# A change to a kernel

A Trainium2 kernel in raw Bass. Each change is traced through the code before it is run; then its result is given, and at the end why.

## The inputs

From the reference program:

~~~python
D_MODEL = 1024
BATCH = 1
SEQ = 256
DEPTH = 1
DEC_BATCH = 8
DEC_SEQ = 4
PAST_LEN = 2048
PAGE_SIZE = 128
D_MIX = D_MODEL
SSD_WIDTH = D_MIX // 2
SSD_HEAD_DIM = 64
SSD_HEADS = SSD_WIDTH // SSD_HEAD_DIM
SSD_GROUPS = 2
HEADS_PER_GROUP = SSD_HEADS // SSD_GROUPS
D_STATE = 128
CONV_W = 4
CONV_DIM = SSD_WIDTH + 2 * SSD_GROUPS * D_STATE
SSD_CHUNK = 128
MLP_WIDTH = D_MIX - SSD_WIDTH
MLP_HEADS = 8
MLP_HEAD_DIM = MLP_WIDTH // MLP_HEADS
MLP_CHUNK = 128
IN_DIM = SSD_WIDTH + CONV_DIM + SSD_HEADS + 2 * MLP_WIDTH
N_EXPERTS = 32
TOP_K = 4
D_FF = D_MODEL
SWIGLU_LIMIT = 7.0
SWIGLU_ALPHA = 1.702
MOE_BLOCK = 128
PLE_DIM = 256
EPS = 1e-6
kernel_name = "hymba_ssd_chunkmlp_moe_step"
~~~

The reference program's inputs, by name, type and shape:

~~~text
x_prompt: float32 [1, 256, 1024]
x_sample: float32 [8, 4, 1024]
state_ssm: float32 [1, 8, 8, 64, 128]
state_conv: float32 [1, 8, 3, 1024]
p_prompt: float32 [1, 1, 256, 256]
p_sample: float32 [1, 8, 4, 256]
norm_mix_g: float32 [1, 1024]
w_in: float32 [1, 1024, 2568]
conv_w: float32 [1, 4, 1024]
conv_b: float32 [1, 1024]
dt_bias: float32 [1, 8]
a_log: float32 [1, 8]
d_skip: float32 [1, 8]
ssd_norm_g: float32 [1, 512]
v_norm_g: float32 [1, 512]
v_norm_b: float32 [1, 512]
w_spatial: float32 [1, 8, 128, 128]
b_spatial: float32 [1, 8, 128]
mlp_out_g: float32 [1, 512]
w_out: float32 [1, 1024, 1024]
norm_moe_g: float32 [1, 1024]
w_router: float32 [1, 1024, 32]
b_router: float32 [1, 32]
w_up: float32 [1, 32, 1024, 2048]
b_up: float32 [1, 32, 2048]
w_down: float32 [1, 32, 1024, 1024]
b_down: float32 [1, 32, 1024]
norm_ple_g: float32 [1, 1024]
w_ple_gate: float32 [1, 1024, 1024]
w_ple_proj: float32 [1, 256, 1024]
norm_final_g: float32 [1024]
~~~

## The kernel

This version passes the check below. Parts that the changes do not touch are left out, as marked.

~~~python
from contextlib import ExitStack
import concourse.bass as bass
from concourse import mybir
ALU = mybir.AluOpType
ACT = mybir.ActivationFunctionType
AX_X = mybir.AxisListType.X
F32 = mybir.dt.float32
BF16 = mybir.dt.bfloat16
I32 = mybir.dt.int32
P = 128
D = 1024
KD = D // P
T_PROMPT, B_S, L_S = 256, 8, 4
T_S = B_S * L_S
T = T_PROMPT + T_S
ROWS = [128, 128, T_S]
TOK = [slice(0, 128), slice(128, 256), slice(256, T)]
NCH = 3
ORDER = (2, 0, 1)
SSD, HEADS, HD, GROUPS, HPG, N_ST = 512, 8, 64, 2, 4, 128
CONV = 1024
MLP, MHEADS, MHD = 512, 8, 64
NE, TOPK, FF = 32, 4, 1024
PLE = 256
CAP = 64
PASSES = -(-T // CAP)
NCOL = PASSES * NE + 2
# ... lines 28 to 30 left out
def plan_psum():
    both = [(c, hf) for c in range(NCH) for hf in range(2)]
    jobs = [("gx", 1, None)]
# ... lines 34 to 43 left out
    jobs += [(("h0T", b), 1, (2, 3, 4, 5)) for b in range(B_S)]
    jobs += [(("st", c), 1, (7, 0)) for c in range(2)]
    jobs += [(("yd", 0), 1, 2), (("yd", 1), 1, 3), ("yo1", 1, 4), (("yd", 2), 1, 5)]
    jobs += [("zuv2", 8, 7)] + [(("ns", 0, t), 4, (2, 3, 4, 5)) for t in range(4)] + [(("v", 0), 1, 6)]
    jobs += [(("ns", 1, t), 4, (0, 1, 2, 3)) for t in range(4)] + [(("v", 1), 1, 7), ("hf", 1, 4)]
    jobs += [(("u", 0), 1, 5), (("u", 1), 1, 6)]
    few = (7, 6, 5)
    jobs += [(("cat", c, 0), 1, (2, 3, 4)) for c in ORDER] + [(("sp", n), 1, few) for n in (2, "a", "b")]
    jobs += [(("wo", 2), 4, 0)] + [(("wo", c, hf), 1, 1 + 2 * c + hf) for c in range(2) for hf in range(2)]
    jobs += [(("cat", c, 1), 1, few) for c in ORDER]
    jobs += [(("mT", 2, 0), 1, 5), (("mT", 2, 1), 1, 6), (("lgT", 2), 1, 7), (("lg", 2), 1, 0)]
    jobs += [(("mT", 0, 0), 1, 1), (("mT", 0, 1), 1, 2), (("lgT", 0), 1, 7), (("lg", 0), 1, 0), (("mT", 1, 0), 1, 5)]
# ... lines 56 to 62 stand in the diff
            place[name] = (list(full), list(free))
            continue
        if not isinstance(bank, int):
# ... lines 66 to 72 left out
def build(nc, I, O):
    PS = plan_psum()
    ctx = ExitStack()
    with ctx:
        def sb(name, shape, dt=F32):
            return ctx.enter_context(nc.sbuf_tensor(name, shape, dt))
        def semaphores(text):
            return {n: ctx.enter_context(nc.semaphore(n)) for n in text.split()}
# ... lines 81 to 84 left out
        ident, upper, strict, ones, negm = (sb(n, [P, P]) for n in ("ident", "upper", "strict", "ones", "negm"))
# ... lines 86 to 105 left out
        npi = sb("npi", [1, 2], I32)
# ... lines 107 to 127 left out
        rdiag, rsb, pbrow = view(6912, NCH, P), view(7296, T), view(7584, 3 * HEADS)[0:1]
# ... lines 129 to 167 left out
        gsel = view(7168, NCH, P)
        aT_flat = aT[:, :, :].rearrange("p k t -> p (k t)")
        xT = aT_flat[:, 0:1024].rearrange("p (x k s) -> p x k s", x=2, k=KD)
        ysb = aT_flat[:, 1024:2048]
        sel = aT_flat[:, 2048:2240].bitcast(BF16).rearrange("p (x c s) -> p x c s", x=2, c=NCH)
        pos_t, gate_t = view(15872, NCH, NCOL), view(16358, NCH, NCOL)
# ... lines 174 to 176 left out
        gselT = view(17620, T)
# ... lines 178 to 196 left out
        w_pg = ring[:, 0:8192].rearrange("p (k n) -> p k n", k=KD)
        N_TILES, UP_TILES, N_BUFS, BODY, MID = 6, 4, 8, 4, 4
        def buf(x, j):
            return (N_TILES * x + j) % N_BUFS
        def nth(q, x, j):
            return (BODY * N_TILES // N_BUFS) * q + (N_TILES * x + j) // N_BUFS + 1
        def tile_of(x, j, n=1):
            r = buf(x, j)
            return ring[:, 4096 * r:4096 * (r + n)] if r < N_TILES else view(7680 + 4096 * (r - N_TILES), 4096 * n)
        def up_cols(x, j, a, hf, n):
            row = tile_of(x, j)[:, 2048 * a:2048 * a + 2048]
            return row.rearrange("p (q h m w) -> p q h m w", h=2, m=2, w=4)[:, :, hf, n, :]
        bank = [ctx.enter_context(nc.psum_tensor(f"bank{b}", [P, 512], F32)) for b in range(8)]
        bup_split = nc.dram_tensor("bup_split", [3, NE, 2 * FF + D], BF16, kind="Internal").ap()
        bank_full = [ctx.enter_context(nc.semaphore(f"bank_full{b}")) for b in range(8)]
        bank_free = [ctx.enter_context(nc.semaphore(f"bank_free{b}")) for b in range(8)]
# ... lines 213 to 219 stand in the diff
            "gm_in pre_ok root_ok xact_ok xdtd_ok xt_full xt_ready y_full y_ok y_out ygs yn_ok yo_ok ysb_ok z_in")
        xbc_in = [ctx.enter_context(nc.semaphore(f"xbc_in{q}")) for q in range(5)]
        x_in = [ctx.enter_context(nc.semaphore(f"x_in{c}")) for c in range(NCH)]
        pw_in = [ctx.enter_context(nc.semaphore(f"pw_in{q}")) for q in range(2)]
        w_full = [ctx.enter_context(nc.semaphore(f"w_full{s}")) for s in range(N_BUFS)]
        s_full = [ctx.enter_context(nc.semaphore(f"s_full{s}")) for s in range(2)]
        s_free = [ctx.enter_context(nc.semaphore(f"s_free{s}")) for s in range(2)]
        SCATTER = [(2, None), (0, 0), (0, 1), (1, 0), (1, 1)]
        S_JOBS = [3, 2]
        S_READS = [4, 2]
        S_BASE = 8
# ... lines 231 to 234 left out
        def stored(eng, name):
            b, _, _, after = PS[name]
            eng.wait_ge(bank_free[b], after)
        def scatter_reads(j):
            return sum(2 if SCATTER[m][0] == 2 else 1 for m in range(j % 2, j + 1, 2))
        def freed(name):
            return bank_free[PS[name][0]]
        PP, PP_BANK = [(2, None), (0, 0), (0, 1), (1, 0), (1, 1)], [3, 5, 6, 7, 0]
# ... lines 243 to 248 stand in the diff
        N_CONST = 9
        CV_ROWS = T_S + (L_S + 3) * B_S
        CH = [(c, hf) for c in range(NCH) for hf in range(2)]
        hs3 = lambda ap: ap.rearrange("p (h d) -> p h d", d=HD)
        def over(ap, shape):
            return ap.unsqueeze(2).to_broadcast(shape)
        block = ctx.enter_context(nc.Block())
        @block.sync
        def _(sp):
# ... lines 258 to 260 left out
            sp.dma_start(h[0:T_S, 2, :], I["x_sample"].rearrange("b s d -> (b s) d")).then_inc(x_in[2], 16)
            w_in = I["w_in"][0].rearrange("(k p) n -> p k n", p=P)
            o = SSD + CONV
            for q, ks in enumerate(XBC_PIECES):
                sp.dma_start(w_xbc[:, ks, :], w_in[:, ks, SSD:o]).then_inc(xbc_in[q], 16)
                if q == 2:
                    with nc.allow_non_contiguous_dma(reason="eight dt columns"):
                        sp.dma_start(w_dt, w_in[:, :, o:o + HEADS]).then_inc(S["dt_in"], 16)
            sp.dma_start(wsp, I["w_spatial"][0].rearrange("h i j -> i h j")).then_inc(S["wsp_in"], 16)
            sp.dma_start(bsn[0:MHEADS, :], I["b_spatial"][0]).then_inc(S["bs_in"], 16)
            sp.dma_start(brow[:, :], I["b_router"][0].partition_broadcast(P)).then_inc(S["brow_in"], 16)
# ... lines 272 to 274 left out
            sp.dma_start(bup_f[:, 512:768], I["b_down"][0].rearrange("e (q n) -> (e q) n", n=256)).then_inc(S["bup_in"], 16)
            sp.dma_start(w_zuv[1], w_in[:, :, o + HEADS:o + HEADS + MLP]).then_inc(S["u_in"], 16)
            sp.dma_start(w_zuv[2], w_in[:, :, o + HEADS + MLP:o + HEADS + 2 * MLP]).then_inc(S["v_in"], 16)
            sp.dma_start(vgb[:, 0, :], I["v_norm_g"][0].partition_broadcast(P)).then_inc(S["vgb_in"], 16)
            sp.dma_start(vgb[:, 1, :], I["v_norm_b"][0].partition_broadcast(P)).then_inc(S["vgb_in"], 16)
            sp.dma_start(wrt[:, :, :], I["w_router"][0].rearrange("(k p) n -> p k n", p=P)).then_inc(S["wrt_in"], 16)
# ... lines 281 to 283 left out
            sp.dma_start(h0, I["state_ssm"][0].rearrange("b h q n -> b (h q) n").rearrange("b (t p) n -> p b t n", p=P))\
              .then_inc(S["h0_in"], 16)
            b, full, _, _ = PS[("xbc", 7)]
            sp.wait_ge(bank_full[b], full)
            sp.dma_start(w_o, I["w_out"][0].rearrange("(k p) n -> p k n", p=P)).then_inc(S["wo_in"], 16)
# ... lines 289 to 295 left out
            def down_rows(ap, j):
                rows = ap.rearrange("(p b) n -> p b n", b=8)
                return rows[:, 4 * j:4 * j + 4, :].rearrange("p b n -> p (b n)")
# ... lines 299 to 332 left out
            def fetch(i, e, x, js=range(N_TILES)):
                for j in js:
                    before, k = (i - 2, j + 4) if j < 2 else (i - 1, j - 2)
                    if k < 3:
                        sp.wait_ge(S["w_used"], 4 * before + k + 2)
                    elif k == 3:
                        sp.wait_ge(S["up_full"], 2 * before + 2)
                    elif k == 4:
                        sp.wait_ge(S["w_used"], 4 * before + 5)
                    else:
                        sp.wait_ge(S["y_full"], before + 2)
                    fetch_tile(e, x, j)
            def fetch_wide(i, e, x, js=(0, 2, 4)):
                for j in js:
                    if j == 0:
                        sp.wait_ge(S["y_full"], i)
                        fetch_pair(e, x, 0)
                    elif j == 2:
                        sp.wait_ge(S["w_used"], 4 * (i - 1) + 3)
                        fetch_pair(e, x, 2)
                    else:
                        sp.wait_ge(S["up_full"], 2 * (i - 1) + 2)
                        fetch_pair(e, x, 4)
            last = NE // BODY - 1
            second = up_rows(I["w_up"][0][1], 2, False).rearrange("p (a n) -> p a n", a=2)
            for a in range(2):
                sp.wait_ge(S["w_used"], a + 1)
                sp.dma_start(tile_of(1, 2)[:, 2048 * a:2048 * a + 2048], second[:, a, :]).then_inc(w_full[buf(1, 2)], 16)
# ... lines 361 to 364 left out
            with sp.Fori(1, last) as q:
                for x in range(BODY):
                    fetch_wide(BODY * q + x, BODY * q + x, x)
            sp.wait_ge(S["npass_ok"], 2)
            n_pass = sp.value_load(npi[0:1, 0:1], min_val=1, max_val=PASSES)
            n_more = sp.value_load(npi[0:1, 1:2], min_val=0, max_val=PASSES - 1)
            with sp.If(n_pass > 1):
                with sp.Fori(0, n_more) as r:
                    for x in range(BODY):
                        fetch_wide(r * NE + BODY * last + x, BODY * last + x, x)
                    with sp.Fori(0, last) as q:
# ... lines 376 to 382 stand in the diff
                sp.dma_start(w_pg[:, 4 * q:4 * q + 4, :], wpg[:, 4 * q:4 * q + 4, :]).then_inc(pw_in[q], 16)
            sp.wait_ge(S["h_ok"], 6)
            sp.dma_start(gfin, I["norm_final_g"].partition_broadcast(P)).then_inc(S["gf_in"], 16)
            ypr = O["y_prompt"].rearrange("a (c p) d -> p (a c) d", p=P)
            for n, c in enumerate(ORDER):
                for hf in ((1,) if c == 1 else (0, 1)):
                    half = slice(512 * hf, 512 * hf + 512)
                    sp.wait_ge(S["yo_ok"], 5 if c == 1 else 2 * n + hf + 1)
                    if c < 2:
                        sp.dma_start(ypr[:, c, half], yout[:, c, half]).then_inc(S["y_out"], 16)
# ... lines 393 to 397 left out
        def _(pool):
# ... lines 399 to 404 left out
            pool.affine_select(out=ident[:, :], in_=ident[:, :], compare_op=ALU.not_equal, fill=1.0,
                               base=0, pattern=[[-1, P]], channel_multiplier=1).then_inc(S["ident_ok"], 1)
# ... lines 407 to 499 left out
            def row_rstd(n):
# ... lines 501 to 507 left out
                for k in range(3):
                    step(pool.tensor_scalar(t, out, v, out, ALU.mult, ALU.mult))
                    last = pool.tensor_scalar(out, t, 1.5, out, ALU.add, ALU.mult)
# ... lines 511 to 525 left out
        def _(pe):
            def open_bank(name):
                b, _, before, _ = PS[name]
# ... lines 529 to 550 left out
            def rows_product(tag, c, w, ks=range(KD), first=True, last=True, src=aT, halves=(0, 1), split=False):
                for hf in ((None,) if c == 2 else halves):
                    name = (tag, 2) if c == 2 else (tag, c, hf)
                    o = open_bank(name) if first else bank[PS[name][0]]
                    sums = 2 if split and c == 2 else 1
                    for k in ks:
                        start, stop = first and k - ks[0] < sums, last and ks[-1] - k < sums
                        for f in ((0, 1) if c == 2 else (hf,)):
                            at = T_S * (2 * (k % sums) + f)
                            out = o[at:at + T_S, :] if c == 2 else o[:, :]
                            mm = pe.matmul(out, src[:, k, TOK[c]], w[:, k, 512 * f:512 * f + 512], start=start, stop=stop)
                    if last:
                        close_bank(name, mm)
                return mm
# ... lines 565 to 589 left out
            pe.wait_ge(S["rdiag_ok"], NCH)
            o = open_bank("rsb")
            for c in range(NCH):
                mm = pe.matmul(o[:, TOK[c]], ones[0:ROWS[c], :], rdiag[0:ROWS[c], c, 0:ROWS[c]], start=True, stop=True)
            close_bank("rsb", mm)
            pe.wait_ge(S["dt_in"], 16)
            o = cleared("dtT")
            for k in range(KD):
# ... lines 598 to 608 stand in the diff
            pe.wait_ge(S["sel8_ok"], 1)
            stored(pe, "dtT")
            o = open_bank("dt")
            for c in range(NCH):
                mm = pe.matmul(o[0:ROWS[c], 8 * c:8 * c + 8], dtT[:, TOK[c]], sel8, start=True, stop=True)
# ... lines 614 to 802 left out
            def out_product(c, hf=None, ks=range(4, 8)):
                if ks[0] == 4 and hf != 1:
                    stored(pe, ("cat", c, 1))
                rows_product("wo", c, w_o, ks, first=False, last=ks[-1] == 7, split=True,
                             halves=(0, 1) if hf is None else (hf,))
# ... lines 808 to 904 left out
            def gather(x):
                for d in range(KD):
                    cols = slice(4 * P * (d // 4) + d % 4, 4 * P * (d // 4 + 1), 4)
                    out = bank[2][:, CAP * d:CAP * d + CAP]
                    pe.matmul(out, mbs[0:96, cols], sel[0:96, x, 2, :], start=True, stop=False)
                    for c in range(2):
                        for t in range(3):
                            mm = pe.matmul(out, mbf[:, c, t, cols], sel[:, x, c, :], start=False,
                                           stop=(c == 1 and t == 2))
                mm.then_inc(S["xt_full"], 1)
            pe.sem_inc(S["y_full"], 1)
            for sem in s_full:
                pe.sem_inc(sem, S_BASE)
# ... lines 918 to 935 stand in the diff
                for j in range(UP_TILES):
                    if first and j == 2:
                        pe.wait_ge(S["xt_ready"], 2)
                    pe.wait_ge(w_full[buf(x, j)], landed(q, x, j))
                    row_first = first and j == 0
                    for n, a in ((0, 0), (1, 0), (0, 1), (1, 1)) if row_first else ((0, 0), (0, 1), (1, 0), (1, 1)):
                        for hf in range(2):
                            mm = pe.matmul(bank[n][CAP * hf:CAP * hf + CAP, :], xT[:, odd, 2 * j + a, :],
# ... lines 944 to 946 left out
                        if j == 3 and a == 1:
                            mm.then_inc(S["up_full"], 1)
                    if j < 3:
                        mm.then_inc(S["w_used"], 1)
                    if add_before and j < 3:
# ... lines 952 to 977 stand in the diff
                              b_down3[:, 512 * hf:512 * hf + 512], start=True, stop=False)
                pe.wait_ge(S["a0_free"], i + 2)
                for k in range(8):
# ... lines 981 to 988 stand in the diff
                                       start=False, stop=(k == 7))
                    if k == 7:
# ... lines 991 to 993 left out
            for x in range(BODY):
                expert(0, x, x == 2, x == 0)
            with pe.Fori(1, MID) as q:
                for x in range(BODY):
                    expert(q, x, x % 2 == 0)
            pe.wait_ge(S["pr_in"], 48)
            pe.wait_ge(S["up_free"], 2 * BODY * MID + 1)
# ... lines 1001 to 1004 left out
            pe.wait_ge(S["a0_free"], BODY * MID + 1)
            pe.wait_ge(S["a1_free"], 3 * PAIRS + 1)
            for j in range(2):
                pe.wait_ge(s_free[j], S_READS[j] * (PAIRS - 1) + S_BASE)
            pe.wait_ge(S["pt_free"], 2)
            for (c, hf), b in zip(PP, PP_BANK):
                for k in range(2):
                    for f in ((0, 1) if c == 2 else (hf,)):
                        out = bank[b][T_S * f:T_S * f + T_S, :] if c == 2 else bank[b][:, :]
                        mm = pe.matmul(out, pT[:, k, TOK[c]], w_pp[:, k, 512 * f:512 * f + 512],
                                       start=(k == 0), stop=(k == 1))
                mm.then_inc(S["pp_full"], 1)
# ... lines 1017 to 1049 stand in the diff
                    mm = pe.matmul(o[:, 0:256], aT[:, k, TOK[1]], w_pg[:, k, 512 + 256 * n:768 + 256 * n],
                                   start=(k == 0), stop=(k == KD - 1))
                close_bank(("pg", 1, 1 + n), mm)
        @block.scalar
        def _(act):
# ... lines 1055 to 1059 left out
            act.dma_start(grow[0:KD, :], I["norm_mix_g"][0].rearrange("(k p) -> k p", p=P)).then_inc(S["g_in"], 16)
            act.dma_start(prow[0:24, :], I["state_conv"][0].rearrange("b k n -> (b k) n")).then_inc(S["par_in"], 16)
            act.dma_start(prow[24:28, :], I["conv_w"][0]).then_inc(S["par_in"], 16)
            act.dma_start(prow[28:29, :], I["conv_b"]).then_inc(S["par_in"], 16)
            act.dma_start(prow[29:30, 0:SSD], I["ssd_norm_g"]).then_inc(S["par_in"], 16)
# ... lines 1065 to 1073 stand in the diff
                act.activation(scratch, src, ACT.Square, accum_out=sums).then_inc(S[sem], 1)
            act.wait_ge(S["vinit"], 1)
            for c in range(NCH):
# ... lines 1077 to 1080 left out
            act.activation(rsb, o[:, 0:T], ACT.Copy).then_inc(freed("rsb"), 1)
            o = filled(act, "dtT")
            act.activation(dtT, o[:, 0:T], ACT.Copy).then_inc(freed("dtT"), 1)
            o = filled(act, "par")
            act.wait_ge(freed("par"), PS["par"][2] + 2)
            act.activation(xps[:, :, 0:3, :],
                           o[:, 0:32 * KD].rearrange("p (k n) -> p k n", k=KD)[:, :, 0:24]
                           .rearrange("p k (b j) -> p k j b", b=B_S), ACT.Copy).then_inc(freed("par"), 1)
# ... lines 1089 to 1092 left out
            def first_tap(t):
                stored(act, ("xbc", t))
                for out, src in zip(conv_out(t), (xp[:, t, 0:T_PROMPT], xps[:, t, 0:L_S, :])):
                    act.activation(out, src, ACT.Identity, bias=pf[:, t, 4:5], scale=pf[:, t, 0:1]).then_inc(S["tap_ok"], 1)
# ... lines 1097 to 1101 left out
            act.activation(aneg, pb[:, HEADS:2 * HEADS], ACT.Exp).then_inc(S["anexp"], 1)
# ... lines 1103 to 1113 left out
            act.activation(eac, acum, ACT.Exp).then_inc(S["eac_ok"], 1)
# ... lines 1115 to 1212 left out
            def half_squares(hf):
                stored(act, ("wo", 1, hf))
                half = slice(512 * hf, 512 * hf + 512)
                squares(rem[:, 1, half], h[:, 1, half], (ss_o, ss_f2)[hf][:, 1:2], "hss", 2 + hf)
            def part(n, k):
# ... lines 1218 to 1223 left out
                else:
                    act.wait_ge(S["r1_ok"], n + 1)
                    r1 = slice(T_S, 2 * T_S) if c == 2 else r
                    act.activation(mbs[r1, :] if c == 2 else mbf[:, c, 1, :], rem[r1, c, :], ACT.Copy).then_inc(S["m2_ok"], 1)
            def logits_out(c):
                o = filled(act, ("lgT", c))
                act.activation(lgs[:, TOK[c]], o[:, 0:ROWS[c]], ACT.Copy).then_inc(freed(("lgT", c)), 1)
            def gate_exp(n):
# ... lines 1232 to 1234 left out
                act.activation(ex[r, c, 0:NE], lgt[r, c, 0:NE], ACT.Exp, bias=top4[r, c, 7:8]).then_inc(S["gex"], 1)
# ... lines 1236 to 1246 left out
            act.activation(aT[:, 0:4, TOK[1]], o[:, :].rearrange("p (k t) -> p k t", k=4), ACT.Copy).then_inc(freed(("mT", 1, 0)), 1)
            act.activation(rs_m[:, 0:1], ss_x[:, 1:2], ACT.Sqrt)
            half_squares(1)
            act.wait_ge(S["hss"], 4)
# ... lines 1251 to 1254 left out
            part(1, 1)
            part(2, 1)
            for n in range(NCH):
# ... lines 1258 to 1283 stand in the diff
                for x in range(BODY):
                    expert(q, x)
            for k in range(2):
                act.wait_ge(S["pt_full"], k + 1)
                act.activation(pT[:, k, :], bank[k][:, 0:T], ACT.Copy).then_inc(S["pt_free"], 1)
            act.wait_ge(S["pp_full"], 5)
            for hf in range(2):
                act.activation(pp[0:T_S, 2, 512 * hf:512 * hf + 512], bank[PP_BANK[0]][T_S * hf:T_S * hf + T_S, :], ACT.Copy)\
# ... lines 1292 to 1303 stand in the diff
            act.wait_ge(S["rs_p_ok"], 1)
            for hf in range(2):
                half = slice(512 * hf, 512 * hf + 512)
                act.wait_ge(S["pg_sum"], hf + 1)
                act.activation(pgs[0:T_S, 2, half], pgs[0:T_S, 2, half], ACT.Sigmoid, scale=rs_p[0:T_S, 2:3])\
                   .then_inc(S["pg_sig"], 1)
            act.wait_ge(S["rs_p_ok"], 2)
            act.wait_ge(S["fss"], 3)
            def gate_0(hf):
                o = filled(act, ("pg", 0, hf))
                act.activation(pgs[:, 0, 512 * hf:512 * hf + 512], o[:, :], ACT.Sigmoid, scale=rs_p[:, 0:1])\
                   .then_inc(freed(("pg", 0, hf)), 1)
            def row_end(n, hf):
                c = ORDER[n]
                r = slice(0, ROWS[c])
                half = slice(512 * hf, 512 * hf + 512)
                act.wait_ge(S["hfin"], 2 * n + hf + 1)
# ... lines 1321 to 1327 left out
            def last_gate(n):
                o = filled(act, ("pg", 1, n))
                piece = PIECES[n]
                act.activation(pgs[:, 1, piece], o[:, 0:piece.stop - piece.start], ACT.Sigmoid, scale=rs_p[:, 1:2])\
                   .then_inc(freed(("pg", 1, n)), 1)
            def last_squares(n):
                act.wait_ge(S["hfin"], 5 + n)
# ... lines 1335 to 1342 left out
            act.wait_ge(S["fin_ss"], 7)
# ... lines 1344 to 1350 left out
        def _(dve):
# ... lines 1352 to 1361 left out
            def rstd(out, sums, total, sem=None):
# ... lines 1363 to 1368 left out
                for n in range(3):
# ... lines 1370 to 1374 left out
                    last = stt(out, t, 1.5, out, ALU.add, ALU.mult)
# ... lines 1376 to 1390 left out
            def turned(tag, g, order):
                for c, hf in order:
                    o = filled(dve, (tag, c, hf))
                    n = ROWS[c]
                    tt(aT[:, 4 * hf:4 * hf + 4, TOK[c]], o[:, 0:4 * n].rearrange("p (k t) -> p k t", k=4),
                       over(pf[:, 4 * hf:4 * hf + 4, g], [P, 4, n]), ALU.mult).then_inc(freed((tag, c, hf)), 1)
# ... lines 1397 to 1416 left out
            def convolve(t):
# ... lines 1418 to 1421 left out
                last = [0, 0]
# ... lines 1423 to 1535 left out
            _, _, before, _ = PS["yos"]
# ... lines 1537 to 1695 left out
            def places(p, cs=slice(0, NCH)):
                return put(ts(pos_t[:, cs, NE * p:NE * p + NE], prk[:, cs, 0:NE], float(-1 - CAP * p), None, ALU.add))
            def choose_bias(x, i):
                dve.tensor_copy(chosen[:, x, :], one_hot[:, bass.ds(i, 1)].to_broadcast([96, CAP])).then_inc(S["oh_ok"], 1)
            def pick(x, i):
                at = pos_t[:, :, bass.ds(i, 1)].to_broadcast([P, NCH, CAP])
                tt(sel[:, x, :, :], iota[:, :].unsqueeze(1).to_broadcast([P, NCH, CAP]), at, ALU.is_equal)\
                    .then_inc(S["sel_ok"], 1)
# ... lines 1704 to 1758 left out
            def gathered(x, n):
                dve.wait_ge(S["xt_full"], n + 1)
                tt(xT[:, x, :, :], bank[2][:, :].rearrange("p (k s) -> p k s", k=KD), over(gmoe[:, :], [P, KD, CAP]),
                   ALU.mult).then_inc(S["xt_ready"], 1)
            dve.wait_ge(S["gm_in"], 32)
            for hf in range(2):
                ks = slice(4 * hf, 4 * hf + 4)
                dve.wait_ge(S["xt_full"], hf + 1)
                tt(xT[:, 0, ks, :], bank[XT0_BANKS[hf]][:, 0:4 * CAP].rearrange("p (k s) -> p k s", k=4),
                   over(gmoe2[:, ks], [P, 4, CAP]), ALU.mult).then_inc(S["xt_ready"], 1)
# ... lines 1769 to 1774 left out
            tt(sel[:, 0, 0:2, :], iota[:, :].unsqueeze(1).to_broadcast([P, 2, CAP]),
               pos_t[:, 0:2, 0:1].to_broadcast([P, 2, CAP]), ALU.is_equal).then_inc(S["sel_ok"], 1)
# ... lines 1777 to 1780 left out
            dve.tensor_copy(npi[:, 1:2], npf[0:1, 5:6]).then_inc(S["npass_ok"], 1)
            dve.tensor_copy(npi[:, 0:1], npf[0:1, 6:7]).then_inc(S["npass_ok"], 1)
            for n, c in enumerate(ORDER):
                r = slice(0, ROWS[c])
                dve.wait_ge(S["gex"], n + 1)
# ... lines 1786 to 1795 left out
            def add_pair(m):
                for j, (c, hf) in enumerate(SCATTER):
                    r = slice(0, ROWS[c])
                    dve.wait_ge(s_full[j % 2], S_JOBS[j % 2] * m + j // 2 + 1 + S_BASE)
                    for n, f in enumerate((hf,) if c < 2 else (0, 1)):
                        part = h[r, c, 512 * f:512 * f + 512]
                        at = T_S * f if c == 2 else 0
# ... lines 1803 to 1815 stand in the diff
                    dve.wait_ge(S["up_full"], 2 * i + 1 + n)
                    cols = bank[n][:, :].rearrange("p (f two) -> p f two", two=2)
                    half = slice(256 * n, 256 * n + 256)
                    ts(sg[:, half], cols[:, :, 0], LIMIT, None, ALU.min).then_inc(S["g_ready"], 1)
                    ts(sl[:, half], cols[:, :, 1], LIMIT, -LIMIT, ALU.min, ALU.max).then_inc(S["up_free"], 1)
                    dve.wait_ge(S["up_free"], 2 * i + 2 + n)
                    stt(sl[:, half], sl[:, half], 1.0, sg[:, half], ALU.add, ALU.mult).then_inc(S["gl_ok"], 1)
# ... lines 1823 to 1831 stand in the diff
                for x in range(BODY):
                    expert(q, x, x % 2 == 0)
            dve.wait_ge(S["pp_full"], 5)
            for c, hf, b in ((0, 0, PP_BANK[1]), (1, 0, PP_BANK[3]), (1, 1, PP_BANK[4])):
# ... lines 1836 to 1853 stand in the diff
            rstd(rs_p[:, 0:2], ss_p[:, 0:2], D, "rs_p_ok")
            def gated(n, halves=(0, 1)):
                c = ORDER[n]
                r = slice(0, ROWS[c])
                for hf in halves:
                    half = slice(512 * hf, 512 * hf + 512)
# ... lines 1860 to 1864 left out
                    tt(h[r, c, half], h[r, c, half], pgs[r, c, half], ALU.add).then_inc(S["hfin"], 1)
            def final(n):
                c = ORDER[n]
                r = slice(0, ROWS[c])
                dve.wait_ge(S["fin_ss"], 2 * n + 2)
                step(tt(ss_f[:, c:c + 1], ss_f[:, c:c + 1], ss_f2[:, c:c + 1], ALU.add))
                rstd(rs_f[:, c:c + 1], ss_f[:, c:c + 1], D)
                for hf in range(2):
                    half = slice(512 * hf, 512 * hf + 512)
# ... lines 1874 to 1876 left out
            for hf in range(2):
                half = slice(512 * hf, 512 * hf + 512)
                dve.tensor_copy(pgs[0:T_S, 2, half], o[T_S * hf:T_S * hf + T_S, :]).then_inc(freed(("pg", 2)), 1)
            for hf in range(2):
                half = slice(512 * hf, 512 * hf + 512)
                dve.wait_ge(freed(("pg", 2)), PS[("pg", 2)][2] + 1 + hf)
# ... lines 1883 to 1886 left out
            dve.wait_ge(S["gf_in"], 16)
# ... lines 1888 to 1937 left out
~~~

## The check

Each version is built for the chip and then run in the instruction-level simulator with its race detector on. The run must end, and the outputs must be finite and agree with the reference within bounds. A version can fail by a data race, a semaphore race, a deadlock, NaN or inf, wrong values, a read of memory that it has not written, or a refusal by the build. The simulator fills memory that was never written with NaN and refuses most reads of bytes that still belong to an earlier tile. The race detector takes semaphore waits and drains, with what follows from them, as order. Queue order serves between TensorE's matmuls and transposes, except in the row-tile case below; on another engine it does not order a compute instruction's write after an earlier compute instruction's read, whatever the distance. It also counts as data races, when nothing orders them, two engines on one PSUM bank and 32-partition quadrant, reads included; two matmuls from different row tiles of one tiling mode into one bank and quadrant; and two Pool instructions in which different Q7 cores both read or both write the same 16 partitions, the cores being counted from each operand's start partition. A wait on an engine's compute instruction covers its earlier compute instructions. Most reads of SBUF or PSUM bytes last written under another tensor's name are refused, padding included.

## Change 1, to the kernel above

~~~diff
--- before.py
+++ after.py
@@ -56,7 +56,7 @@
     jobs += [("pos", 4, 6), (("mT", 1, 1), 1, 7), (("lgT", 1), 1, 3), (("lg", 1), 1, 4), ("pos1", 3, 3), ("end_moe", 0, None)]
     jobs += [(("nT", 2, 0), 1, 2), (("nT", 2, 1), 1, 4), (("nT", 0, 0), 1, 7), (("nT", 0, 1), 1, 5)]
     jobs += [(("nT", 1, 0), 1, 6), (("nT", 1, 1), 1, 0)]
-    jobs += [(("pg", 2), 2, 3)] + [(("pg", *ch), 1, b) for ch, b in (((0, 0), 1), ((0, 1), 2), ((1, 0), 4), ((1, 1), 5), ((1, 2), 6))]
+    jobs += [(("pg", 2), 2, 2)] + [(("pg", *ch), 1, b) for ch, b in (((0, 0), 1), ((0, 1), 3), ((1, 0), 4), ((1, 1), 5), ((1, 2), 6))]
     place, full, free, turn = {}, [0] * 8, [0] * 8, {}
     for name, reads, bank in jobs:
         if name == "end_moe":
@@ -213,7 +213,7 @@
         S = semaphores(
             "a_ok ach act_ready bias_in oh_ok oh_tab aex_ok anexp a0_free a0_full a1_free a1_full bmask_ok brow_in bs_in bup_in "
             "bup_parts bup_stored cmask_ok consts conv_ok cv_out dec_in dt_in sel8_ok dtabs dtadd dtexp dtln "
-            "eac_ok fin_ss fss g_ok g_ready gex gf_in gl_ok g_in rdiag_ok rs_ok zuv_ok tap_ok nac_ok rsg_ok rsv_ok vz_ok pbr_in h0_in h0t_used hf_out hfin hss ident_ok idle_ok "
+            "eac_ok fin_ss fss g_ok g_ready gex gf_in gl_ok g_in rdiag_ok rs_ok zuv_ok tap_ok nac_ok rsg_ok rsv_ok vz_ok last_in h0_in h0t_used hf_out hfin hss ident_ok idle_ok "
             "lexp m1_ok m2_ok m3_ok m_ok mask_ok mix_done mix_ok mss h_ok ngm_ok npass_ok "
             "ns_out pads par_in pch pg_sig pg_sum pp_free pp_full pr_in pt_free pt_full r1_ok rs_p_ok rso_ok sel0_ok sel_ok sig_ready sumsq tables "
             "u_in up_free up_full v_in v_out vch vgb_in vinit vn_ok w_used wmask wo_half wo_in wrt_in wrt_ok wsp_in "
@@ -243,6 +243,7 @@
         PAIRS = BODY * MID // 2
         BANK_END = PS["end_moe"]
         LAST_BANK = [5, 6, 0, 1, 3]
+        LAST_JOBS, LAST_ORDER = [1, 2, 0, 3, 4], (0, 2, 1)
         XT0_BANKS = (2, 5)
         PIECES = [slice(0, 512), slice(512, 768), slice(768, 1024)]
         XBC_PIECES = [slice(0, 1), slice(1, 2), slice(2, 4), slice(4, 6), slice(6, 8)]
@@ -376,7 +377,14 @@
                         for x in range(BODY):
                             fetch_wide(r * NE + NE + BODY * q + x, BODY * q + x, x)
             for x in range(BODY):
-                (fetch_wide if x < 2 else fetch)(n_more * NE + BODY * last + x, BODY * last + x, x)
+                if x < 2:
+                    fetch_wide(n_more * NE + BODY * last + x, BODY * last + x, x)
+                else:
+                    fetch(n_more * NE + BODY * last + x, BODY * last + x, x, range(N_TILES if x == 2 else N_TILES - 1))
+            final = down_rows(I["w_down"][0][NE - 1], 1).rearrange("p (a n) -> p a n", a=2)
+            sp.wait_ge(S["up_full"], n_more * (2 * NE) + 2 * NE - 2)
+            sp.dma_start(tile_of(3, 5)[:, 0:2048], final[:, 0, :]).then_inc(w_full[buf(3, 5)], 16)
+            sp.dma_start(tile_of(3, 5)[:, 2048:4096], final[:, 1, :]).then_inc(S["last_in"], 16)
             sp.wait_ge(S["up_full"], n_pass * (2 * NE))
             wpg = I["w_ple_gate"][0].rearrange("(k p) n -> p k n", p=P)
             for q in range(2):
@@ -598,11 +606,10 @@
                 at = T_S * (k % 4)
                 mm = pe.matmul(o[at:at + HEADS, 0:T], w_dt[:, k, :], aT[:, k, :], start=(k < 4), stop=(k >= 4))
             close_bank("dtT", mm)
-            pe.wait_ge(S["par_in"], 16 * 7)
+            pe.wait_ge(S["par_in"], 16 * 10)
             o = open_bank("par")
             for k in range(KD):
                 pe.transpose(o[:, 32 * k:32 * k + 32], prow[0:32, k * P:(k + 1) * P], ident[0:32, 0:32])
-            pe.wait_ge(S["pbr_in"], 16 * 3)
             mm = pe.matmul(o[:, 256:256 + 3 * HEADS], ones[0:1, :], pbrow, start=True, stop=True)
             close_bank("par", mm)
             project_xbc((0,), range(4, 8))
@@ -918,18 +925,28 @@
             def landed(q, x, j):
                 in_halves = buf(x, j) == buf(1, 2) and not (isinstance(q, int) and (q, x) == (0, 0))
                 return 16 * (nth(q, x, j) + (1 if in_halves else 0))
-            def scatter(m, jobs):
+            def scatter(m, jobs, slots=slice(0, 2 * CAP), waited=False):
                 for j in jobs:
                     c, hf = SCATTER[j]
                     before = scatter_reads(j - 2) if j >= 2 else 0
-                    pe.wait_ge(s_free[j % 2], S_READS[j % 2] * m + before + S_BASE)
+                    if not waited:
+                        pe.wait_ge(s_free[j % 2], S_READS[j % 2] * m + before + S_BASE)
                     o = bank[5 + j % 2]
                     for f in ((hf,) if c < 2 else (0, 1)):
-                        mm = pe.matmul(o[:, :] if c < 2 else o[T_S * f:T_S * f + T_S, :], gselT[:, TOK[c]],
-                                       ysb[:, 512 * f:512 * f + 512], start=True, stop=True)
+                        mm = pe.matmul(o[:, :] if c < 2 else o[T_S * f:T_S * f + T_S, :], gselT[slots, TOK[c]],
+                                       ysb[slots, 512 * f:512 * f + 512], start=True, stop=True)
                     mm.then_inc(s_full[j % 2], 1)
-            def expert(q, x, add_before, first=False):
+            def turn_selection(gates, places):
+                pe.wait_ge(S["g_ok"], gates)
+                pe.wait_ge(S["a1_free"], places)
+                for c in range(NCH):
+                    mm = pe.transpose(bank[7][:, TOK[c]], gsel[0:ROWS[c], c, :], ident[0:ROWS[c], 0:ROWS[c]])
+                mm.then_inc(S["a1_full"], 1)
+            def expert(q, x, add_before, first=False, end=False):
                 i, m, odd = BODY * q + x, 2 * q + x // 2, x % 2
+                single, final = end and x == BODY - 2, end and x == BODY - 1
+                places = 3 * m + odd + (1 if final else 0)
+                turns = 1 if odd or single else 0
                 if not first:
                     up_bias(i, odd)
                 pe.wait_ge(S["xt_ready"], 1 if first else i + 2)
@@ -952,26 +969,35 @@
                         if j == 0:
                             pe.wait_ge(S["ysb_ok"], 4 * (m - 1) + 5)
                         scatter(m - 1, ((0, 1), (2, 3), (4,))[j])
-                pe.wait_ge(S["sel_ok"], i + 2)
-                if first:
-                    pe.wait_ge(S["m3_ok"], 3)
-                gather(1 - odd)
-                if odd:
-                    pe.wait_ge(S["g_ok"], i + 1)
-                    pe.wait_ge(S["a1_free"], 3 * m + 2)
-                    for c in range(NCH):
-                        mm = pe.transpose(bank[7][:, TOK[c]], gsel[0:ROWS[c], c, :], ident[0:ROWS[c], 0:ROWS[c]])
-                    mm.then_inc(S["a1_full"], 1)
-                for n in range(2):
+                    if final and j < 3:
+                        if j == 0:
+                            pe.wait_ge(S["ysb_ok"], 4 * m + 3)
+                            pe.wait_ge(s_free[0], S_READS[0] * m + S_BASE)
+                        scatter(m, ((1,), (2, 3), (4,))[j], slice(0, CAP))
+                        if j == 0:
+                            scatter(m, (0,), slice(0, CAP), waited=True)
+                        if j == 2:
+                            turn_selection(i + 2, places + 1)
+                if not final:
+                    pe.wait_ge(S["sel_ok"], i + 2)
+                    if first:
+                        pe.wait_ge(S["m3_ok"], 3)
+                    gather(1 - odd)
+                    if odd or single:
+                        turn_selection(i + 1, places + 1)
+                def turn_act(n):
                     if n == 0:
                         pe.wait_ge(S["a0_free"], i + 1)
                     else:
-                        pe.wait_ge(S["a1_free"], 3 * m + 2 * odd + 1)
+                        pe.wait_ge(S["a1_free"], places + turns + 1)
                     pe.wait_ge(S["act_ready"], 2 * i + 2 + n)
                     for b in range(2):
                         mm = pe.transpose(bank[7 if n else 3][:, b * P:(b + 1) * P],
                                           act_h[:, 256 * n + b:256 * n + 256:2], ident[:, :])
                     mm.then_inc(S["a1_full"] if n else S["a0_full"], 1)
+                turn_act(0)
+                if not final:
+                    turn_act(1)
                 pe.wait_ge(S["ysb_ok"], 2 * i + 1)
                 for hf in range(2):
                     pe.matmul(bank[4][CAP * hf:CAP * hf + CAP, :], chosen[:, odd, :],
@@ -981,8 +1007,12 @@
                     t, b = divmod(k, 4)
                     if b == 0:
                         pe.wait_ge(w_full[buf(x, UP_TILES + t)], landed(q, x, UP_TILES + t))
+                    if final and k == 6:
+                        pe.wait_ge(S["last_in"], 16)
                     if k == 2:
-                        pe.wait_ge(S["a1_free"], 3 * m + 2 * odd + 2)
+                        if final:
+                            turn_act(1)
+                        pe.wait_ge(S["a1_free"], places + turns + 2)
                     for hf in range(2):
                         mm = pe.matmul(bank[4][CAP * hf:CAP * hf + CAP, :], actT[:, b, t, :],
                                        tile_of(x, UP_TILES + t)[:, 1024 * b + 512 * hf:1024 * b + 512 * hf + 512],
@@ -1017,33 +1047,48 @@
             pe.wait_ge(S["pp_free"], 6)
             pe.wait_ge(S["npass_ok"], 2)
             n_pass = pe.value_load(npi[0:1, 0:1], min_val=1, max_val=PASSES)
-            with pe.Fori(MID, n_pass * (NE // BODY)) as q:
+            n_more = pe.value_load(npi[0:1, 1:2], min_val=0, max_val=PASSES - 1)
+            with pe.Fori(MID, n_more * (NE // BODY) + (NE // BODY - 1)) as q:
                 for x in range(BODY):
                     expert(q, x, x % 2 == 0)
-            pe.wait_ge(S["xt_ready"], n_pass * NE + 2)
+            for x in range(BODY):
+                expert(n_more * (NE // BODY) + (NE // BODY - 1), x, x % 2 == 0, end=True)
             pe.wait_ge(S["up_free"], n_pass * (2 * NE) + 1)
             for j in range(2):
-                pe.wait_ge(s_free[j], n_pass * (NE // 2 * S_READS[j]) - S_READS[j] + S_BASE)
+                pe.wait_ge(s_free[j], n_pass * (NE // 2 * S_READS[j]) + S_BASE)
+            pe.wait_ge(S["a1_free"], n_pass * (3 * NE // 2) + 2)
             pe.wait_ge(S["ysb_ok"], n_pass * (2 * NE) + 1)
-            for j, ((c, hf), b) in enumerate(zip(SCATTER, LAST_BANK)):
+            for j in LAST_JOBS:
+                (c, hf), b = SCATTER[j], LAST_BANK[j]
                 for f in ((hf,) if c < 2 else (0, 1)):
-                    mm = pe.matmul(bank[b][:, :] if c < 2 else bank[b][T_S * f:T_S * f + T_S, :], gselT[:, TOK[c]],
-                                   ysb[:, 512 * f:512 * f + 512], start=True, stop=True)
+                    half = slice(CAP * f, CAP * f + CAP)
+                    mm = pe.matmul(bank[b][:, :] if c < 2 else bank[b][T_S * f:T_S * f + T_S, :], gselT[half, TOK[c]],
+                                   ysb[half, 0:512], start=True, stop=True)
                 mm.then_inc(s_full[j % 2], 1)
-            for n, c in enumerate(ORDER):
+            def turn_last(n):
+                c = LAST_ORDER[n]
                 pe.wait_ge(S["h_ok"], 2 * n + 2)
                 transposed(("nT", c, 0), h, c)
                 transposed(("nT", c, 1), h, c, 4)
-            for c in ORDER:
+            def rows_turned(c):
                 stored(pe, ("nT", c, 0))
                 stored(pe, ("nT", c, 1))
-                if c == 2:
-                    pe.wait_ge(pw_in[0], 16)
-                    rows_product("pg", 2, w_pg, range(4), last=False, split=True)
-                    pe.wait_ge(pw_in[1], 16)
-                    rows_product("pg", 2, w_pg, range(4, 8), first=False, split=True)
-                else:
-                    rows_product("pg", c, w_pg, halves=(0, 1) if c == 0 else (0,))
+            turn_last(0)
+            turn_last(1)
+            stored(pe, ("nT", 0, 0))
+            pe.wait_ge(pw_in[0], 16)
+            pe.wait_ge(S["h_ok"], 5)
+            rows_product("pg", 0, w_pg, range(4), last=False, halves=(0,))
+            turn_last(2)
+            rows_product("pg", 0, w_pg, range(4), last=False, halves=(1,))
+            rows_turned(2)
+            rows_product("pg", 2, w_pg, range(4), last=False, split=True)
+            rows_turned(0)
+            pe.wait_ge(pw_in[1], 16)
+            rows_product("pg", 2, w_pg, range(4, 8), first=False, split=True)
+            rows_product("pg", 0, w_pg, range(4, 8), first=False)
+            rows_turned(1)
+            rows_product("pg", 1, w_pg, halves=(0,))
             for n in range(2):
                 o = open_bank(("pg", 1, 1 + n))
                 for k in range(KD):
@@ -1065,9 +1110,9 @@
             act.dma_start(prow[29:30, SSD:D], I["mlp_out_g"]).then_inc(S["par_in"], 16)
             act.dma_start(prow[30:31, :], I["norm_moe_g"]).then_inc(S["par_in"], 16)
             act.dma_start(prow[31:32, :], I["norm_ple_g"]).then_inc(S["par_in"], 16)
-            act.dma_start(pbrow[:, 0:HEADS], I["dt_bias"]).then_inc(S["pbr_in"], 16)
-            act.dma_start(pbrow[:, HEADS:2 * HEADS], I["a_log"]).then_inc(S["pbr_in"], 16)
-            act.dma_start(pbrow[:, 2 * HEADS:], I["d_skip"]).then_inc(S["pbr_in"], 16)
+            act.dma_start(pbrow[:, 0:HEADS], I["dt_bias"]).then_inc(S["par_in"], 16)
+            act.dma_start(pbrow[:, HEADS:2 * HEADS], I["a_log"]).then_inc(S["par_in"], 16)
+            act.dma_start(pbrow[:, 2 * HEADS:], I["d_skip"]).then_inc(S["par_in"], 16)
             def squares(scratch, src, sums, sem, n):
                 if n:
                     act.wait_ge(S[sem], n)
@@ -1258,26 +1303,36 @@
                 gate_exp(n)
             for sem in (S["a0_free"], S["a1_free"], S["ysb_ok"]):
                 act.sem_inc(sem, 1)
-            def expert(q, x):
+            def expert(q, x, end=False):
                 i, m, odd = BODY * q + x, 2 * q + x // 2, x % 2
+                single, final = end and x == BODY - 2, end and x == BODY - 1
+                places = 3 * m + odd + (1 if final else 0)
+                turns = 1 if odd or single else 0
+                def selection_out():
+                    act.wait_ge(S["a1_full"], places + 1)
+                    act.activation(gselT, bank[7][:, 0:T], ACT.Copy).then_inc(S["a1_free"], 1)
+                if final:
+                    selection_out()
                 act.wait_ge(S["act_ready"], 2 * i + 1)
                 for n in range(2):
                     act.wait_ge(S["g_ready"], 2 * i + 1 + n)
                     act.activation(sq[:, 256 * n:256 * n + 256], sg[:, 256 * n:256 * n + 256], ACT.Sigmoid,
                                    scale=ALPHA).then_inc(S["sig_ready"], 1)
-                if odd:
-                    act.wait_ge(S["a1_full"], 3 * m + 2)
-                    act.activation(gselT, bank[7][:, 0:T], ACT.Copy).then_inc(S["a1_free"], 1)
+                if single or odd and not final:
+                    selection_out()
                 act.wait_ge(S["y_full"], i + 1)
                 act.wait_ge(S["a0_full"], i + 1)
                 act.activation(actT[:, 0:2, :, :].rearrange("p f a s -> p (f a s)"), bank[3][:, 0:2 * P], ACT.Copy)\
                    .then_inc(S["a0_free"], 1)
-                act.wait_ge(S["a1_full"], 3 * m + 2 * odd + 1)
+                act.wait_ge(S["a1_full"], places + turns + 1)
                 act.activation(actT[:, 2:4, :, :].rearrange("p f a s -> p (f a s)"), bank[7][:, 0:2 * P], ACT.Copy)\
                    .then_inc(S["a1_free"], 1)
                 act.wait_ge(S["y_full"], i + 2)
-                act.activation(ysb[CAP * odd:CAP * odd + CAP, 0:512], bank[4][0:CAP, :], ACT.Copy)\
-                   .then_inc(S["ysb_ok"], 1)
+                if final:
+                    act.activation(ysb[:, 0:256], bank[4][:, 0:256], ACT.Copy).then_inc(S["ysb_ok"], 1)
+                else:
+                    act.activation(ysb[CAP * odd:CAP * odd + CAP, 0:512], bank[4][0:CAP, :], ACT.Copy)\
+                       .then_inc(S["ysb_ok"], 1)
             for x in range(BODY):
                 expert(0, x)
             with act.Fori(1, MID) as q:
@@ -1292,12 +1347,14 @@
                    .then_inc(S["pp_free"], 1)
             act.activation(pp[:, 0, 512:], bank[PP_BANK[2]][:, :], ACT.Copy).then_inc(S["pp_free"], 1)
             act.wait_ge(S["npass_ok"], 2)
-            n_pass = act.value_load(npi[0:1, 0:1], min_val=1, max_val=PASSES)
-            with act.Fori(MID, n_pass * (NE // BODY)) as q:
+            n_more = act.value_load(npi[0:1, 1:2], min_val=0, max_val=PASSES - 1)
+            with act.Fori(MID, n_more * (NE // BODY) + (NE // BODY - 1)) as q:
                 for x in range(BODY):
                     expert(q, x)
+            for x in range(BODY):
+                expert(n_more * (NE // BODY) + (NE // BODY - 1), x, end=True)
             jt = view(3072, D)
-            for n, c in enumerate(ORDER):
+            for n, c in enumerate(LAST_ORDER):
                 r = slice(0, ROWS[c])
                 act.wait_ge(S["h_ok"], 2 * n + 2)
                 squares(jt[r, :], h[r, c, :], ss_p[r, c:c + 1], "fss", n)
@@ -1803,13 +1860,18 @@
                         before = scatter_reads(j - 2) if j >= 2 else 0
                         dve.wait_ge(s_free[j % 2], S_READS[j % 2] * m + before + n + S_BASE)
                         tt(part, part, bank[5 + j % 2][at:at + ROWS[c], :], ALU.add).then_inc(s_free[j % 2], 1)
-            def expert(q, x, add_before):
+            def expert(q, x, add_before, final=False):
                 i, m, odd = BODY * q + x, 2 * q + x // 2, x % 2
-                pick(1 - odd, i + 1)
-                choose_bias(1 - odd, i + 1)
+                if not final:
+                    pick(1 - odd, i + 1)
+                    choose_bias(1 - odd, i + 1)
                 dve.wait_ge(S["sel_ok"], i + 1)
                 tt(gsel[:, :, CAP * odd:CAP * odd + CAP], sel[:, odd, :, :],
                    gate_t[:, :, bass.ds(i, 1)].to_broadcast([P, NCH, CAP]), ALU.mult).then_inc(S["g_ok"], 1)
+                if final:
+                    tt(gsel[:, :, 0:CAP], sel[:, odd, :, :],
+                       gate_t[:, :, bass.ds(i, 1)].to_broadcast([P, NCH, CAP]), ALU.mult).then_inc(S["g_ok"], 1)
+                    add_pair(m)
                 if add_before:
                     add_pair(m - 1)
                 for n in range(2):
@@ -1823,9 +1885,14 @@
                     dve.wait_ge(S["gl_ok"], 2 * i + 1 + n)
                     dve.wait_ge(S["sig_ready"], 2 * i + 1 + n)
                     tt(act_h[:, half], sl[:, half], sq[:, half], ALU.mult).then_inc(S["act_ready"], 1)
-                gathered(1 - odd, i + 2)
+                if not final:
+                    gathered(1 - odd, i + 2)
                 dve.wait_ge(S["y_full"], i + 2)
-                dve.tensor_copy(ysb[CAP * odd:CAP * odd + CAP, 512:1024], bank[4][CAP:2 * CAP, :]).then_inc(S["ysb_ok"], 1)
+                if final:
+                    dve.tensor_copy(ysb[:, 256:512], bank[4][:, 256:512]).then_inc(S["ysb_ok"], 1)
+                else:
+                    dve.tensor_copy(ysb[CAP * odd:CAP * odd + CAP, 512:1024], bank[4][CAP:2 * CAP, :])\
+                       .then_inc(S["ysb_ok"], 1)
             for x in range(BODY):
                 expert(0, x, x == 2)
             with dve.Fori(1, MID) as q:
@@ -1836,18 +1903,27 @@
                 dve.tensor_copy(pp[:, c, 512 * hf:512 * hf + 512], bank[b][:, :]).then_inc(S["pp_free"], 1)
             dve.wait_ge(S["npass_ok"], 2)
             n_pass = dve.value_load(npi[0:1, 0:1], min_val=1, max_val=PASSES)
-            with dve.Fori(MID, n_pass * (NE // BODY)) as q:
+            n_more = dve.value_load(npi[0:1, 1:2], min_val=0, max_val=PASSES - 1)
+            with dve.Fori(MID, n_more * (NE // BODY) + (NE // BODY - 1)) as q:
                 for x in range(BODY):
                     expert(q, x, x % 2 == 0)
-            for j, ((c, hf), b) in enumerate(zip(SCATTER, LAST_BANK)):
-                r = slice(0, ROWS[c])
-                dve.wait_ge(s_full[j % 2], n_pass * (NE // 2 * S_JOBS[j % 2]) - S_JOBS[j % 2] + j // 2 + 1 + S_BASE)
+            for x in range(BODY):
+                expert(n_more * (NE // BODY) + (NE // BODY - 1), x, x % 2 == 0, x == BODY - 1)
+            def add_last(j):
+                (c, hf), b = SCATTER[j], LAST_BANK[j]
+                r = slice(0, ROWS[c])
+                dve.wait_ge(s_full[j % 2], n_pass * (NE // 2 * S_JOBS[j % 2]) + j // 2 + 1 + S_BASE)
                 for f in ((hf,) if c < 2 else (0, 1)):
                     part = h[r, c, 512 * f:512 * f + 512]
                     at = T_S * f if c == 2 else 0
                     tt(part, part, bank[b][at:at + ROWS[c], :], ALU.add).then_inc(S["h_ok"], 1)
-            turned("nT", 7, [(c, hf) for c in ORDER for hf in range(2)])
-            dve.wait_ge(S["fss"], 1)
+            for j in LAST_JOBS[0:3]:
+                add_last(j)
+            turned("nT", 7, [(0, 0)])
+            for j in LAST_JOBS[3:5]:
+                add_last(j)
+            turned("nT", 7, [(2, 0), (2, 1), (0, 1), (1, 0), (1, 1)])
+            dve.wait_ge(S["fss"], 2)
             rstd(rs_p[:, 2:3], ss_p[:, 2:3], D, "rs_p_ok")
             dve.wait_ge(S["fss"], 3)
             dve.wait_ge(S["rs_p_ok"], 1)
~~~

### Trace

1. The diff, hunk by hunk.
   - `plan_psum`: `("pg", 2)` moves from bank 3 to bank 2, and `("pg", 0, 1)` from bank 2 to bank 3. The nT banks stay (2,0):2, (2,1):4, (0,0):7, (0,1):5, (1,0):6, (1,1):0.
   - Semaphores: `pbr_in` goes, `last_in` comes.
   - Constants: `LAST_JOBS = [1, 2, 0, 3, 4]` and `LAST_ORDER = (0, 2, 1)`.
   - Sync: the last down tile (3,5) is fetched in two halves, on `w_full[7]` and `last_in`.
   - PE `par`: one wait of 160 on `par_in`.
   - PE `scatter` takes slots; `turn_selection` and the `single` and `final` forms of expert are new.
   - PE tail: the last four experts are peeled, and the last scatters and the nT/pg sequence are reordered.
   - Scalar: the three pbrow DMAs now count on `par_in`; expert and the tail squares change.
   - DVE: `final` form of expert, then `add_last` and `turned` in a new order.

2. `par_in`: seven visible increments (state_conv, conv_w, conv_b, ssd_norm_g, mlp_out_g, norm_moe_g, norm_ple_g) plus three give 10·16 = 160. The wait is for the full sum, so partial completions cannot satisfy it. Closed.

3. Split fetch. `buf(3,5)` = 23 % 8 = 7. Its former tenant is tile 15 of the body, (x=2, j=3), read by expert 30's up product. With one pass the wait is `up_full` >= 62 = 2·30+2, which `fetch` would also use for j=5 (k=3). The first half adds 16 to `w_full[7]`, as `landed` expects; k=6 is t=1, b=2, column 2048, preceded by the `last_in` wait of 16. Closed.

4. Counts on `a1`, one pass, base 1.
   - Expert 30 (m=15, places=45, turns=1): selection waits `a1_free` 46 and makes `a1_full` 46; scalar waits 46. `turn_act(1)` waits 47; scalar waits `a1_full` 47; PE then waits 48.
   - Expert 31: places = 45+1+1 = 47. Selection waits 48 and scalar waits `a1_full` 48. `turn_act(1)` waits 49, PE then waits 49+1 = 50.
   - The tail waits 48+2 = 50.
   - Scalar copies the selection before its sigmoids, matching PE, which issues it at j=2, before `turn_act`.
   Do PE and scalar wait on each other? Selection 33 on `g_ok` needs only the two gsel writes, which DVE issues before `add_pair(m)`. No cycle.

5. Final scatter. `ysb_ok` >= 4·15+3 = 63 equals base 1 plus 2·31. `s_free[0]` is waited at 60+8 and `s_free[1]` at 30+8, both after pair 14. Job 1 goes before job 0, on the other bank; DVE's `add_pair(15)` waits job 0 first and then job 1, both issued. Only slots 0:64 are read, rows that expert 30 wrote. The gselT overwrite by scalar waits for `a1_full` 48, whose transposes follow all final scatters on PE, and MATMULs complete in program order. Closed.

6. Expert 31's output. Bank 4 rows 0:64 hold columns 0:512, rows 64:128 hold columns 512:1024. Scalar copies columns 0:256 and DVE 256:512 over all 128 rows; gsel carries the same selection in both slot halves. The last scatter uses `gselT[half]` with `ysb[half, 0:512]`, half = 64f. Both operands start on the same partition. Both ysb copies are awaited by `ysb_ok` 65. But bank 4 is then read by scalar and DVE at once, on one bank and the same quadrants: scalar `bank[4][:, 0:256]`, DVE `bank[4][:, 256:512]`. What orders them?
   - Scalar: `act.wait_ge(S["y_full"], i + 2)` then the copy with `.then_inc(S["ysb_ok"], 1)`.
   - DVE: `dve.wait_ge(S["y_full"], i + 2)` then `dve.tensor_copy(ysb[:, 256:512], bank[4][:, 256:512])`.
   Both are released by the same `y_full` 33 and neither waits on the other. The old form had scalar on `bank[4][0:CAP, :]` and DVE on `bank[4][CAP:2 * CAP, :]`: quadrants 0-1 against 2-3. The new form puts both engines on quadrants 0 to 3 of bank 4. The Trainium skill's PSUM page states that ScalarE read with VectorE read on one bank × quadrant raises `PSUM_COLLISION`, disjoint columns included, and the check counts reads. This is a bank conflict, present on every run.

7. Last scatters. PE issues jobs 1, 2, 0, 3, 4 on banks 6, 0, 5, 1, 3. `s_full[0]` rises for 2, 0, 4. DVE's `add_last(2)` waits for +2, so it needs job 0 as well, which PE issues without waiting. It is conservative and cannot hang. `s_free` is awaited at 64+8 and 32+8, both full.

8. `h_ok` values on DVE: job 1 gives 1, job 2 gives 2, job 0 (two adds from bank 5) gives 3 and 4, job 3 gives 5, job 4 gives 6.
   `turn_last(0)` has c=0 and waits `h_ok` 2, then transposes into nT(0,0) on bank 7 and nT(0,1) on bank 5. Bank 5 holds job 0, which DVE reads in the third call, at `tt(part, part, bank[b][at:at + ROWS[c], :], ALU.add)` with rows 0:32 and 32:64. Does another wait cover this? Those adds signal only `h_ok`; `open_bank` goes by `bank_free`, which no printed tail add increments. The body of `transposed` is left out, but the printed wait covers only jobs 1 and 2. The transposes write partitions 0:128 of bank 5 while the adds may still be reading. In the old order `h_ok` 2 meant that bank 5 had been read. A second data race.

9. Remaining tail. Bank 1 for pg(0,0) has `h_ok` 5, so job 3 is read. Bank 3 for pg(0,1) follows `turn_last(2)`, which waits 6. Bank 2 for pg 2 follows `rows_turned(2)`. Banks 6 and 0 for nT(1,·) follow 6. `fss` 2 covers c=2 under `LAST_ORDER`, and 3 covers c=1. Nothing there fails.

10. Weighing. Two faults of one class: scalar and DVE reading bank 4 on all quadrants after the same `y_full` 33, and PE overwriting bank 5 after `h_ok` 2. The bank 4 conflict is met first and does not depend on left-out lines. No deadlock or count error precedes it. The forecast is a data race report.

Verdict before the run: it fails with a data race (chance of passing: 3 in 100).

### Result

The version failed with a data race.

~~~text
PsumBankConflict: PSUM bank conflict (core 0): Activation READ(bank4) and the earlier DVE READ(bank4) both use PSUM bank 4, partitions 0-31, and nothing orders them: the earlier instruction is DVE instruction #886 and engine Activation is only synchronized with DVE instructions through #885.
Prior Instruction I-6848 : DVE TensorCopy wait:S[y_full]>=R[DVE_tmp_6765] out=[dt.float32@aT_set+1280:[[2304, 128], [1, 256]]] in=[dt.float32@bank4_set+256:[[512, 128], [1, 256]]]  update:S[ysb_ok]++1
Current Instruction I-5040 : ACT Activation wait:S[y_full]>=R[Activation_tmp_5037] out=[dt.float32@aT_set+1024:[[2304, 128], [1, 256]]] in=[dt.float32@bank4_set:[[512, 128], [1, 256]], 0, 1, 0] func=ActivationFunctionType.Copy  update:S[ysb_ok]++1
~~~

## Trying a fix

Step 6 found this: both copies wait on `y_full`; `aT_set+1024` is `ysb[:, 0:256]`, `aT_set+1280` is `ysb[:, 256:512]`. The repair splits them at partition `CAP` instead. Step 8's bank 5 race goes too: `("nT", 0, 1)` and `("nT", 2, 1)` swap banks 5 and 4.

~~~diff
--- before.py
+++ after.py
@@ -55,5 +55,5 @@
     jobs += [(("mT", 0, 0), 1, 1), (("mT", 0, 1), 1, 2), (("lgT", 0), 1, 7), (("lg", 0), 1, 0), (("mT", 1, 0), 1, 5)]
     jobs += [("pos", 4, 6), (("mT", 1, 1), 1, 7), (("lgT", 1), 1, 3), (("lg", 1), 1, 4), ("pos1", 3, 3), ("end_moe", 0, None)]
-    jobs += [(("nT", 2, 0), 1, 2), (("nT", 2, 1), 1, 4), (("nT", 0, 0), 1, 7), (("nT", 0, 1), 1, 5)]
+    jobs += [(("nT", 2, 0), 1, 2), (("nT", 2, 1), 1, 5), (("nT", 0, 0), 1, 7), (("nT", 0, 1), 1, 4)]
     jobs += [(("nT", 1, 0), 1, 6), (("nT", 1, 1), 1, 0)]
     jobs += [(("pg", 2), 2, 2)] + [(("pg", *ch), 1, b) for ch, b in (((0, 0), 1), ((0, 1), 3), ((1, 0), 4), ((1, 1), 5), ((1, 2), 6))]
@@ -1330,5 +1330,5 @@
                 act.wait_ge(S["y_full"], i + 2)
                 if final:
-                    act.activation(ysb[:, 0:256], bank[4][:, 0:256], ACT.Copy).then_inc(S["ysb_ok"], 1)
+                    act.activation(ysb[0:CAP, 0:512], bank[4][0:CAP, :], ACT.Copy).then_inc(S["ysb_ok"], 1)
                 else:
                     act.activation(ysb[CAP * odd:CAP * odd + CAP, 0:512], bank[4][0:CAP, :], ACT.Copy)\
@@ -1890,5 +1890,5 @@
                 dve.wait_ge(S["y_full"], i + 2)
                 if final:
-                    dve.tensor_copy(ysb[:, 256:512], bank[4][:, 256:512]).then_inc(S["ysb_ok"], 1)
+                    dve.tensor_copy(ysb[CAP:2 * CAP, 0:512], bank[4][CAP:2 * CAP, :]).then_inc(S["ysb_ok"], 1)
                 else:
                     dve.tensor_copy(ysb[CAP * odd:CAP * odd + CAP, 512:1024], bank[4][CAP:2 * CAP, :])\
~~~

The two copies now use quadrants 0-1 and 2-3 of bank 4 and write the same values to the same `ysb` rows. Bank 4 is free for `("nT", 0, 1)` after `ysb_ok` 65, and bank 5 for `("nT", 2, 1)` after `h_ok` 4. No count changes. The remaining risk is a further tail race that the first report hid, likely in left-out lines or a reused `view`. A pass is more probable than not. Chance of passing: 80 in 100.

The patched version passed the check.

The run confirms that the two patched parts together pass; the patched version was not run on a chip. The partition split cures the reported conflict without added order, and the two copies may still overlap. It gives up the change's column split: each copy takes 512 columns of 64 partitions instead of 256 of 128. The `("nT", 0, 1)` and `("nT", 2, 1)` bank swap adds no wait either, but no run tested it alone, so its need is not proven.

## Why change 1 failed

The deciding rule is stated by the check and by the Trainium skill's PSUM page: two engines on one bank and 32-partition quadrant conflict, reads and disjoint columns included. Before the change, the partition split protected these copies, not any wait between the engines.

A chip would be harmed if the reads overlap, which the shared release makes likely: the page measures ScalarE-read with VectorE-read on one bank and quadrant as raising `PSUM_COLLISION` and mostly returning wrong data.

The trace in hindsight. The forecast was right, and step 6 decided it. The failed run's report settles that step only.

Step 8's second fault is likely but was never reported by a run. Its wait for `h_ok` 2 covers jobs 1 and 2, while job 0's adds raise `h_ok` to 3 and 4; the step leans on the left-out body of `transposed`. The patched version lacks this hazard: `("nT", 0, 1)` opens bank 4, whose last copies `ysb_ok` 65 covers, and `("nT", 2, 1)` opens bank 5 in `turn_last(1)`, after `h_ok` 4.

To carry over. When a PSUM copy-out shared by the scalar and vector engines is re-split, list each engine's bank and 32-partition quadrants: two unordered reads conflict even on disjoint columns. When the order of the last jobs changes, recheck which bank each count on a shared semaphore proves read.
